# A change to a kernel

A Trainium2 kernel in raw Bass. Each change is traced through the code before it is run; then its result is given, and at the end why.

## The inputs

From the reference program:

~~~python
D_MODEL = 1024
BATCH = 1
SEQ = 1024
DEPTH = 1
GLA_HEADS = 4
GLA_DK = D_MODEL // 2 // GLA_HEADS
GLA_DV = D_MODEL // GLA_HEADS
GLA_RANK = 16
GLA_TAU = 16.0
GLA_CHUNK = 64
CONV_WIDTH = D_MODEL
CONV_K = 3
N_EXPERTS = 32
TOP_K = 4
D_FF = D_MODEL
SWIGLU_LIMIT = 7.0
SWIGLU_ALPHA = 1.702
EPS = 1e-6
QK_W = GLA_HEADS * GLA_DK
V_W = GLA_HEADS * GLA_DV
SPLITS = (QK_W, QK_W, V_W, V_W, GLA_RANK, CONV_WIDTH, CONV_WIDTH, CONV_WIDTH, D_MODEL, D_MODEL)
IN_PROJ_W = sum(SPLITS)
kernel_name = "hybrid_gla_shortconv_moe_block"
_drawn_inputs = setup_inputs
def setup_inputs(seed: int = 0) -> dict:
    key = jax.random.key(seed)
    ks = jax.random.split(key, 20)
    f32 = jnp.float32
    L, D, E, F = DEPTH, D_MODEL, N_EXPERTS, D_FF
    def nrm(k, shape, scale):
        return jax.random.normal(k, shape, f32) * scale
    return {
        "x": nrm(ks[0], (BATCH, SEQ, D), 1.0),
        "g_mix": 1.0 + nrm(ks[1], (L, D), 0.02),
        "w_in": nrm(ks[2], (L, D, IN_PROJ_W), D ** -0.5),
        "w_alpha_up": nrm(ks[3], (L, GLA_RANK, QK_W), GLA_RANK ** -0.5),
        "b_alpha": nrm(ks[4], (L, QK_W), 0.1),
        "g_gla": 1.0 + nrm(ks[5], (L, GLA_HEADS, GLA_DV), 0.02),
        "w_conv": nrm(ks[6], (L, CONV_K, CONV_WIDTH), CONV_K ** -0.5),
        "w_branch_a": nrm(ks[7], (L, V_W, D), V_W ** -0.5),
        "w_branch_b": nrm(ks[8], (L, CONV_WIDTH, D), CONV_WIDTH ** -0.5),
        "w_out": nrm(ks[9], (L, D, D), D ** -0.5),
        "g_ffn": 1.0 + nrm(ks[10], (L, D), 0.02),
        "w_router": nrm(ks[11], (L, D, E), D ** -0.5),
        "b_router": nrm(ks[12], (L, E), 0.01),
        "w_gate_up": nrm(ks[13], (L, E, D, 2 * F), D ** -0.5),
        "b_gate_up": nrm(ks[14], (L, E, 2 * F), 0.02),
        "w_down": nrm(ks[15], (L, E, F, D), F ** -0.5),
        "b_down": nrm(ks[16], (L, E, D), 0.02),
        "g_final": 1.0 + nrm(ks[17], (D,), 0.02),
    }
def setup_inputs(seed=0):
    import zlib
    import numpy as np
    out = dict(_drawn_inputs(seed))
    spreads = {}
    factors = {'b_gate_up': 5.851, 'b_down': 6.732, 'g_final': 2.873}
    for name, (base, spread) in spreads.items():
        noise = np.random.default_rng([zlib.crc32(name.encode()), seed]).standard_normal(out[name].shape)
        drawn = base * np.exp(spread * noise) if base else spread * noise
        out[name] = __import__('jax').numpy.asarray(drawn.astype(out[name].dtype))
    for name, factor in factors.items():
        out[name] = (out[name] * factor).astype(out[name].dtype)
    return out
~~~

## The kernel

This version passes the check below. Parts that the changes do not touch are left out, as marked.

~~~python
import math
from contextlib import ExitStack
import numpy as np
import concourse.bass as bass
from concourse import mybir
F32 = mybir.dt.float32
F32R = mybir.dt.float32r
BF16 = mybir.dt.bfloat16
I32 = mybir.dt.int32
U32 = mybir.dt.uint32
ALU = mybir.AluOpType
ACT = mybir.ActivationFunctionType
AX = mybir.AxisListType
P = 128
D = 1024
S = 1024
KT = D // P
TT = S // P
HEADS = 4
# ... lines 20 to 23 left out
CHUNK = 64
CONV_K = 3
E = 32
TOP_K = 4
F = 1024
# ... lines 29 to 48 left out
NG = 4
SPILL = P // NG
# ... lines 51 to 53 left out
EX = E + 1
XROWS = S + P
NW = 512
MP = 12
GU = 8
WS = 4
RS = 12
OPEN = 8
ORDER = [(m, 0) for m in range(4, 10)] + [(m, 1) for m in range(4)] + [(10, 0), (11, 0)]
TAIL = (0, 1, 2, 3, 4, 5, 10, 11)
# ... lines 64 to 67 left out
EARLY = 5
SEVEN = 7
LIGHTS = 2
FIRST_SEVEN = 3 * PANELS + LIGHTS
CC, CX, CB, GATE_PANEL = range(4)
SEVEN_ORDER = [(CC, 0), (CX, 0), (GATE_PANEL, 2), (CB, 0), (GATE_PANEL, 3), (CC, 1), (CX, 1), (GATE_PANEL, 4), (CB, 1),
# ... lines 74 to 79 left out
PARTS = (0, 2, 3)
# ... lines 81 to 116 left out
        rows = slice(half * KT // 2, (half + 1) * KT // 2)
# ... lines 118 to 136 left out
        both = self.hi[:, slot // 2].rearrange("p k n -> p (k n)")
# ... lines 138 to 156 left out
def norm_and_transpose(nc, x, g_mix, w_in, w_alpha_up, b_alpha, cst, h_hi, h_lo, alpha_lr, v, w_up, b_up, up_loaded,
                       ring, spare):
    w_view = panel_view(w_in)
    with ExitStack() as ctx:
        def sb(name, shape, dt=F32):
            return ctx.enter_context(nc.sbuf_tensor(f"n_{name}", shape, dt))
        def sem(name):
            return ctx.enter_context(nc.semaphore(f"n_{name}"))
# ... lines 165 to 173 left out
        turned = [ctx.enter_context(nc.psum_tensor(f"n_turned{s}", [P, D], F32)) for s in range(2)]
# ... lines 175 to 219 left out
            def step(ins):
                nonlocal n
                n += 1
                ins.then_inc(made, 1)
                pool.wait_ge(made, n)
# ... lines 225 to 415 left out
def project_qkv(nc, w_in, cst, h_hi, h_lo, alpha_lr, w_up, b_up, up_loaded, mag, soft, v, qk, decay, ring):
    w_view = panel_view(w_in)
    with ExitStack() as ctx:
        def sem(name):
            return ctx.enter_context(nc.semaphore(f"q_{name}"))
        log_a = decay
        banks = [ctx.enter_context(nc.psum_tensor(f"q_bank{b}", [P, 512], F32)) for b in range(RB)]
# ... lines 423 to 554 left out
def attend_and_project(nc, w_in, w_conv, w_branch_b, g_gla, cst, h_hi, h_lo, v, v_r, qk, qk_r, decay, decay_r, work,
                       work_r, ring, banks, gates, o_rows, r_rows, signals):
    w_view = panel_view(w_in)
    with ExitStack() as ctx:
        def sb(name, shape, dt=F32):
            return ctx.enter_context(nc.sbuf_tensor(f"c_{name}", shape, dt))
        def sem(name):
            return ctx.enter_context(nc.semaphore(f"c_{name}"))
# ... lines 563 to 574 left out
        up, down, tail = take(HEADS, P), take(HEADS, P), take(HEADS, P)
# ... lines 576 to 601 left out
        banks = banks + [ctx.enter_context(nc.psum_tensor(f"c_bank{b}", [P, 512], F32)) for b in range(RB, 2 * RB)]
        p_scores, p_turn, p_out, p_gate = banks[0], banks[1], banks[2:4], banks[6:8]
# ... lines 604 to 811 left out
        def _(dve):
# ... lines 813 to 866 left out
            def step(ins):
                nonlocal steps
                steps += 1
                ins.then_inc(t_step, 1)
                dve.wait_ge(t_step, steps)
# ... lines 872 to 933 left out
            def finish(z, r, bank, other, read, nth):
                kind, c = SEVEN_ORDER[z]
# ... lines 936 to 944 left out
            def multiply(z, r, value):
                kind, c = SEVEN_ORDER[z]
# ... lines 947 to 955 left out
            for z in range(SEVENS):
                kind, c = SEVEN_ORDER[z]
                bank = 4 * ((FIRST_SEVEN + z) % 2)
# ... lines 959 to 1014 left out
        def _(pe):
            x_hi, x_lo = (lambda k: h_hi[:, k]), (lambda k: h_lo[:, k])
# ... lines 1017 to 1029 left out
            def update(i):
# ... lines 1031 to 1034 left out
                for h in range(HEADS):
                    for ch in range(2):
                        rows = slice(ch * CHUNK, (ch + 1) * CHUNK)
                        pe.matmul(p_up[ch][h // 2][:, head_cols(h)], k_tok[rows, h],
                                  v[rows, i, h * DV:(h + 1) * DV], start=True, stop=True).then_inc(updated, 1)
            def output(i):
# ... lines 1041 to 1043 left out
                for h in range(HEADS):
                    out = p_out[h // 2][:, head_cols(h)]
                    pe.matmul(out, scores[:, h], v[:, i, h * DV:(h + 1) * DV], start=True, stop=False,
                              skip_group_check=True)
                    pe.matmul(out[0:CHUNK], qk[:, h, i * P:i * P + CHUNK], state[:, 0, h], start=False, stop=False,
                              skip_group_check=True)
                    pe.wait_ge(stated, 2 * HEADS * i + (h + 1))
                    pe.matmul(out[CHUNK:P], qk[:, h, i * P + CHUNK:(i + 1) * P], state[:, 1, h], start=False, stop=True,
                              skip_group_check=True).then_inc(out_done, 1)
# ... lines 1053 to 1089 left out
            for z in range(SEVENS):
                bank, m = 4 * ((FIRST_SEVEN + z) % 2), SEVEN * z
# ... lines 1092 to 1136 left out
def join_branches(nc, w_branch_a, w_branch_b, w_out, cst, h_hi, m_lo, mix, v, m_hi, qk, qk_r, decay, decay_r, work, work_r,
                  ring, banks, gates, r_rows, signals, cleared):
    with ExitStack() as ctx:
        def sem(n):
            return ctx.enter_context(nc.semaphore(f"j_{n}"))
# ... lines 1142 to 1144 left out
        turned = [ctx.enter_context(nc.psum_tensor(f"j_turned{s}", [P, D], F32)) for s in range(2)]
# ... lines 1146 to 1148 left out
        silu_loaded, gated = [sem(f"silu_loaded{s}") for s in range(EARLY)], sem("gated")
        transposed, a_hi_done, a_lo_done = sem("transposed"), sem("a_hi_done"), sem("a_lo_done")
        m_hi_done = sem("m_hi_done")
        ready, taken, mixed = sem("ready"), sem("taken"), sem("mixed")
# ... lines 1153 to 1259 left out
        def _(pe):
            def turn(i):
# ... lines 1262 to 1265 left out
                for k in range(KT):
                    tr = pe.transpose(turned[i % 2][:, k * P:(k + 1) * P], v[:, i, k * P:(k + 1) * P],
# ... lines 1268 to 1288 left out
            for n in range(A, O):
# ... lines 1290 to 1292 left out
                for j in range(4):
                    if n == A and j < 2:
                        early, late = (3, 6) if j == 0 else (2, 4)
                        channel(n, j, a_hi, a_lo, kts=range(0, early))
                        turn(4 + 2 * j)
                        channel(n, j, a_hi, a_lo, kts=range(early, late))
                        turn(5 + 2 * j)
                        channel(n, j, a_hi, a_lo, kts=range(late, KT))
                    else:
                        if n == A and j == 2:
                            pe.wait_ge(a_lo_done, TT)
# ... lines 1304 to 1310 stand in the diff
        def sem(n):
            return ctx.enter_context(nc.semaphore(f"g_{n}"))
# ... lines 1313 to 1333 left out
        count, first, upto = sb("count", [EX, 1]), sb("first", [EX, 2]), sb("upto", [EX, 1])
# ... lines 1335 to 1349 left out
        m_hi_done, m_lo_done, ready, taken = sem("m_hi_done"), sem("m_lo_done"), sem("ready"), sem("taken")
# ... lines 1351 to 1355 left out
        chain, shifted, expd = sem("chain"), sem("shifted"), sem("expd")
        constant, counted, shared, summed = sem("constant"), sem("counted"), sem("shared"), sem("summed")
# ... lines 1358 to 1363 stand in the diff
        block = ctx.enter_context(nc.Block())
        O, END = 10 * PANELS, 11 * PANELS
        LAST, HERE, AHEAD, BEHIND = TT * (PANELS - 1), KT // 2, 2, 5
        @block.sync
        def _(sp):
# ... lines 1369 to 1377 left out
            for quarter in PARTS:
                held_by = slice(E * quarter, E * (quarter + 1))
                sp.dma_start(b_raw[held_by, 0:2 * F], b_gate_up).then_inc(b_loaded, 16)
                sp.dma_start(b_raw[held_by, 2 * F:3 * F], b_down).then_inc(b_loaded, 16)
# ... lines 1382 to 1395 left out
            for i in range(TT):
                sp.wait_ge(taken, LAST + i + 1)
                sp.dma_start(y_rows[i * P:(i + 1) * P, :], x2[:, i]).then_inc(finished, 16)
                if i == TT - 1:
                    for m in range(2, 4):
                        load_panel(sp, w_gate_up, w_down, raw, signals.raw_loaded, m, 0)
# ... lines 1402 to 1407 stand in the diff
            sp.wait_ge(finished, 16 * (TT + 2))
            sp.wait_ge(sent, 16 * TT * TOP_K)
        @block.gpsimd
        def _(pool):
            n = 0
            def step(ins):
                nonlocal n
                n += 1
                ins.then_inc(listed, 1)
                pool.wait_ge(listed, n)
            pool.memset(b_raw[E:2 * E, :], 0.0).then_inc(b_cleared, 1)
# ... lines 1419 to 1424 left out
            pool.sem_inc(blanked, 1)
# ... lines 1426 to 1436 left out
            step(pool.memset(count[upon, :], float(2 * E * ROOM)))
# ... lines 1438 to 1443 left out
            step(pool.memset(limits[0:1, 0, 0:1], -1.0))
# ... lines 1445 to 1450 stand in the diff
                step(pool.iota(row_i[:, :, a, 0], pattern=[[0, TT]], base=0, channel_multiplier=times))
                step(pool.iota(row_i[:, :, a, 1], pattern=[[times * P, TT]], base=0, channel_multiplier=0))
            step(pool.tensor_copy(row_b[:, :, :, :], row_i[:, :, :, :]))
            pool.sem_inc(constant, 1)
            pool.wait_ge(b_loaded, 32 * len(PARTS))
            step(pool.tensor_scalar(b_raw[:, F:2 * F], b_raw[:, F:2 * F], 1.0, None, ALU.add))
            step(pool.tensor_copy(b_split[:, :], b_raw[:, :]))
# ... lines 1458 to 1461 left out
            pool.sem_inc(biased, 1)
            pool.wait_ge(cleared, 16 * E * ROOM // (P * P))
# ... lines 1464 to 1528 left out
        def _(dve):
            done = 0
            def step(ins):
                nonlocal done
                done += 1
                ins.then_inc(chain, 1)
                dve.wait_ge(chain, done)
# ... lines 1536 to 1654 left out
            before = first[:, 0:1]
# ... lines 1656 to 1690 left out
        def _(pe):
            o_hi, o_lo = (lambda k: m_hi[:, k]), (lambda k: m_lo[:, k])
            def turn(i):
# ... lines 1694 to 1696 left out
                for k in range(KT):
                    tr = pe.transpose(turned[i % 2][:, k * P:(k + 1) * P], x2[:, i, k * P:(k + 1) * P],
# ... lines 1699 to 1775 left out
            for k in range(KT):
                tr = pe.transpose(turned[0][:, k * P:(k + 1) * P], xg[:, k * P:(k + 1) * P], cst["ident"][:, :])
                if k % 4 == 3:
                    tr.then_inc(signals.x_turned, 1)
class Signals:
    def __init__(self, nc, ctx):
        def sem(n):
            return ctx.enter_context(nc.semaphore(f"m_{n}"))
# ... lines 1784 to 1792 left out
        self.panel_done = opened("panel_done")
        self.gate_done = opened("gate_done")
        self.gated = opened("gated")
        self.taken = opened("taken")
# ... lines 1797 to 1799 left out
        self.alo = opened("alo")
# ... lines 1801 to 1810 left out
        self.s_turned = opened("s_turned")
        self.s_copied = opened("s_copied")
        self.xs_turned = opened("xs_turned")
        self.xs_copied = opened("xs_copied")
        self.s_stored = opened("s_stored")
        self.waits_met = opened("waits_met")
        self.rows_in = opened("rows_in")
        self.spill_in = opened("spill_in")
        self.in_listed = [sem(f"in_listed{x}") for x in range(2)]
# ... lines 1820 to 1831 stand in the diff
    with ExitStack() as ctx:
        def sb(n, shape, dt=F32):
# ... lines 1834 to 1836 left out
        w_hi, w_lo = sb("w_hi", [P, WS, 2, 2, NW], F32R), sb("w_lo", [P, WS, 2, 2, NW], F32R)
        a_hi, a_lo = sb("a_hi", [P, KT, P], F32R), sb("a_lo", [P, KT, P], F32R)
        xs, a_s = sb("xs", [P, KT, SPILL]), sb("a_s", [P, KT, SPILL])
# ... lines 1840 to 1842 left out
        gate_s, act_s = sb("gate_s", [P, P]), sb("act_s", [P, 2, P])
# ... lines 1844 to 1850 left out
        p_gate, p_lin = [psum(f"gate{j}") for j in range(2)], [psum(f"lin{j}") for j in range(2)]
        p_y = [psum(f"y{b}") for b in range(2)]
        p_turn, p_spill = psum("turn"), psum("spill")
# ... lines 1854 to 1883 left out
        def count(t, p):
            return MP * t + (OPEN + p + 7)
        @block.sync
        def _(sp):
            last = last_super(sp)
            held = registers(sp)
            def body(t, positions):
                hb, nb, _, e_next = about(sp, held, t)
                _, e = place_of(sp, held, t)
                for p in positions:
                    m, later = ORDER[p]
                    if m >= GU:
                        sp.wait_ge(signals.s_dn, 4 * nb + (OPEN + m - (MP - 1)))
                    elif later:
                        sp.wait_ge(signals.s_gu, GU * nb + (m + 1) * hb + OPEN)
                    else:
                        sp.wait_ge(signals.s_gu, GU * nb + (OPEN + m - (GU - 1)))
# ... lines 1901 to 1906 stand in the diff
            for m in range(GU, MP):
                load_panel(sp, w_gate_up, w_down, raw, signals.raw_loaded, m, 0)
            body(0, [p for p in range(MP) if ORDER[p][1]])
            with sp.Fori(1, last) as t:
                body(t, range(MP))
            body(last, TAIL)
            hb, nb, _, _ = about(sp, held, last)
            sp.wait_ge(signals.wlo, count(last, 0))
            sp.sem_inc(signals.waits_met, 1)
            sp.wait_ge(signals.s_gu, GU * nb + 5 * hb + OPEN)
            sp.sem_inc(signals.waits_met, 1)
            sp.dma_start(g[:, :], g_final.partition_broadcast(P)).then_inc(g_loaded, 16)
# ... lines 1919 to 1923 left out
            sp.sem_inc(signals.waits_met, 1)
# ... lines 1925 to 1934 left out
        def _(pool):
            last = last_super(pool)
            here, ahead, gone = registers(pool, "here"), registers(pool, "ahead"), registers(pool, "gone")
            def list_slots(to, signal, row, second):
                pool.dma_start(to[:, 0, :], slot_rows[bass.ds(row, P), 0:2]).then_inc(signal[0], 16)
                with pool.If(second > 0):
# ... lines 1941 to 1954 stand in the diff
                        .then_inc(signals.gathered[1], 16)
            def gather_done(n, second, between):
                pool.wait_ge(signals.gathered[0], 16 * n + 16)
                pool.sem_inc(signals.rows_in, 1)
                with pool.If(second > 0):
                    pool.wait_ge(signals.gathered[1], 16 * between + 16)
                    pool.sem_inc(signals.waits_met, 1)
                pool.sem_inc(signals.spill_in, 1)
            def scatter(t, hb, nb):
                pool.wait_ge(signals.y_stored, 2 * t + (OPEN + 2))
                pool.sem_inc(signals.waits_met, 1)
# ... lines 1966 to 1969 left out
                with pool.If(hb > 0):
                    pool.wait_ge(signals.s_stored, OPEN + nb + 1)
                    pool.sem_inc(signals.waits_met, 1)
# ... lines 1973 to 1976 left out
            def scatter_done(t, hb, nb):
                pool.wait_ge(signals.added[0], 16 * t + 16)
                pool.sem_inc(signals.waits_met, 1)
                with pool.If(hb > 0):
                    pool.wait_ge(signals.added[1], 16 * nb + 16)
                    pool.sem_inc(signals.waits_met, 1)
                pool.sem_inc(signals.scattered, 1)
            def body(t, first=False):
                hb, nb, _, _ = about(pool, here, t)
                row, _ = place_of(pool, here, t)
                second, before, later, _ = about(pool, ahead, t + 2)
# ... lines 1988 to 2001 stand in the diff
            pool.indirect_dma_start(out=xs_g[:, :], out_offset=None, in_=h_quarters,
                                    in_offset=bass.IndirectOffsetOnAxis(ap=slot_in[:, 1, 0:1], axis=0)) \
                .then_inc(signals.first_spill, 16)
            pool.wait_ge(signals.gathered[0], 16)
            pool.sem_inc(signals.rows_in, 1)
            pool.wait_ge(signals.first_spill, 16)
            first_second, _, second, _ = about(pool, here, 0)
# ... lines 2009 to 2017 stand in the diff
            list_slots(slot_in, signals.in_listed, row, second)
# ... lines 2019 to 2026 left out
            pool.sem_inc(signals.waits_met, 1)
# ... lines 2028 to 2030 left out
            with pool.If(hb > 0):
                pool.wait_ge(signals.out_listed[1], 16 * NG * nb + 16 * NG)
                pool.sem_inc(signals.waits_met, 1)
# ... lines 2034 to 2036 left out
            second, _, _, _ = about(pool, ahead, last + 2)
            between = spills_between(pool, ahead, last + 2)
# ... lines 2039 to 2057 left out
        def _(act):
# ... lines 2059 to 2065 left out
            def x_split(r, n):
                act.wait_ge(signals.x_turned, 2 * n + (OPEN + r + 1))
                act.copy(x_hi[:, 4 * r:4 * r + 4].rearrange("p k c -> p (k c)"),
                         (p_gate[0], p_lin[0])[r][:, :]).then_inc(signals.xhi, 1)
            def sigmoid(j, t):
                act.wait_ge(signals.gate_done, 2 * t + (OPEN + j + 1))
                act.wait_ge(signals.activated, 2 * t + (OPEN + j))
                act.activation(gate_t[:, :], p_gate[j][:, :], ACT.Gelu_apprx_sigmoid).then_inc(signals.gated, 1)
# ... lines 2074 to 2079 left out
            def a_split(j, t):
                act.wait_ge(signals.turned, 2 * t + (OPEN + j + 1))
                act.copy(a_hi[:, 4 * j:4 * j + 4].rearrange("p k c -> p (k c)"), p_turn[:, :]).then_inc(signals.ahi, 1)
# ... lines 2083 to 2089 stand in the diff
                act.wait_ge(signals.out_listed[0], 16 * t + 16)
                act.wait_ge(signals.panel_done, at)
                for b in range(2):
                    act.activation(y_out[:, b * NW:(b + 1) * NW], p_y[b][:, :], ACT.Copy,
                                   scale=f32(slot_out[:, 0, 1:2])).then_inc(signals.y_stored, 1)
                with act.If(hb > 0):
                    act.wait_ge(signals.out_listed[1], 16 * NG * nb + 16 * NG)
                    act.wait_ge(signals.s_dn, 4 * nb + (OPEN + 4))
                    act.wait_ge(signals.s_gu, GU * nb + 4 * hb_next + (OPEN + GU))
                    act.activation(ys_out[:, :], s_y, ACT.Copy,
                                   scale=f32(slot_out[:, 1, 1:2])).then_inc(signals.s_stored, 1)
            def root(i, rows):
                if i:
                    act.wait_ge(squared, i)
                act.activation(junk[:, :], rows, ACT.Square, accum_out=stat[:, 0, i:i + 1]).then_inc(squared, 1)
# ... lines 2105 to 2125 left out
            def body(t, tail=False):
                hb, nb, hb_next, _ = about(act, held, t)
# ... lines 2128 to 2173 left out
        def _(dve):
# ... lines 2175 to 2180 left out
            def pick_expert(a, t, signal):
                dve.tensor_scalar(pick[:, a, :], cst["base"][:, :].to_broadcast([P, P]),
                                  expert_f[:, bass.ds(t, 1)], None, ALU.is_equal).then_inc(signal, 1)
            def x_split(r, n):
                dve.wait_ge(signals.xhi, 2 * n + (OPEN + r + 1))
                dve.tensor_tensor(x_lo[:, 4 * r:4 * r + 4].rearrange("p k c -> p (k c)"),
                                  (p_gate[0], p_lin[0])[r][:, :],
                                  f32(x_hi[:, 4 * r:4 * r + 4].rearrange("p k c -> p (k c)")),
                                  ALU.subtract).then_inc(signals.xlo, 1)
            def xs_copy(hb, nb):
                with dve.If(hb > 0):
# ... lines 2192 to 2198 stand in the diff
                dve.wait_ge(signals.turned, 2 * t + (OPEN + j - 1))
                dve.tensor_scalar(act_t[:, j], p_lin[j][:, :], 1.0 + LIMIT, 1.0 - LIMIT, ALU.min, ALU.max) \
                    .then_inc(signals.taken, 1)
                dve.wait_ge(signals.gated, 2 * t + (OPEN + j + 1))
                dve.wait_ge(signals.taken, 2 * t + (OPEN + j + 1))
                dve.scalar_tensor_tensor(out=act_t[:, j], in0=gate_t[:, :], scalar=GATE_MAX,
                                         in1=act_t[:, j], op0=ALU.min, op1=ALU.mult).then_inc(signals.activated, 1)
            def s_activate(j, hb, nb):
                with dve.If(hb > 0):
                    dve.wait_ge(signals.s_gu, GU * nb + (OPEN + 4 * j + 4))
                    dve.wait_ge(signals.s_turned, 2 * nb + (OPEN + j - 1))
# ... lines 2210 to 2213 left out
                    dve.scalar_tensor_tensor(out=act_s[:, j], in0=gate_s[:, :], scalar=GATE_MAX,
                                             in1=act_s[:, j], op0=ALU.min, op1=ALU.mult).then_inc(signals.s_activated, 1)
# ... lines 2216 to 2220 left out
            def body(t, tail=False):
                hb, nb, hb_next, _ = about(dve, held, t)
                for p in range(MP):
                    if p == 1:
                        dve.wait_ge(signals.panel_done, count(t, 4 - MP))
# ... lines 2226 to 2230 left out
                    if p == 3 and not tail:
                        x_split(0, t + 1)
                        dve.wait_ge(signals.panel_done, count(t, 0))
                        pick_expert(0, t + 1, signals.picked_gu)
                    if p == 4 and not tail:
                        x_split(1, t + 1)
                    if p == 4:
# ... lines 2238 to 2249 stand in the diff
                        split(ORDER[TAIL[p + WS]][0], p + WS, count(t, p + WS))
                if tail:
# ... lines 2252 to 2260 left out
            def last_rows(t, hb, nb):
                dve.wait_ge(signals.s_gu, GU * nb + GU * hb + OPEN)
                dve.sem_inc(signals.waits_met, 1)
                for a in range(NG):
                    group = slice(SPILL * a, SPILL * (a + 1))
# ... lines 2266 to 2307 left out
            dve.sem_inc(signals.wlo, 2)
# ... lines 2309 to 2316 left out
        def _(pe):
            def x_turn(n):
                pe.wait_ge(signals.rows_in, n + (OPEN + 1))
                for r, bank in enumerate((p_gate[0], p_lin[0])):
                    for k in range(4):
                        tr = pe.transpose(bank[:, k * P:(k + 1) * P], xg[:, (4 * r + k) * P:(4 * r + k + 1) * P],
                                          cst["ident"][:, :])
                    tr.then_inc(signals.x_turned, 1)
# ... lines 2325 to 2331 stand in the diff
                pe.wait_ge(signals.activated, 2 * t + (OPEN + j + 1))
                for b in range(4):
                    tr = pe.transpose(p_turn[:, b * P:(b + 1) * P], act_t[:, j, b * P:(b + 1) * P],
                                      cst["ident"][:, :])
                tr.then_inc(signals.turned, 1)
# ... lines 2337 to 2341 left out
            def products(m, p, half, out, signal=None, weights=split_weights):
                left_hi, left_lo = (a_hi, a_lo) if m >= GU else (x_hi, x_lo)
                for k in range(2):
                    kt = 2 * (m % 4) + k
                    right_hi, right_lo = weights(m, p, k, half)
                    pe.matmul(out, left_hi[:, kt], right_hi, start=False, stop=False, skip_group_check=True)
                    pe.matmul(out, left_hi[:, kt], right_lo, start=False, stop=False, skip_group_check=True)
                    mm = pe.matmul(out, left_lo[:, kt], right_hi, start=False, stop=kt == KT - 1,
                                   skip_group_check=True)
                if signal is not None:
# ... lines 2352 to 2362 stand in the diff
                if m == GU:
                    bias(p_y[0][:, :], 1, 2 * F)
                    bias(p_y[1][:, :], 1, 2 * F + NW)
                products(m, p, 0, p_y[0][:, :])
                products(m, p, 1, p_y[1][:, :], signals.panel_done)
# ... lines 2368 to 2381 left out
            def s_down(m):
                if m == GU:
                    for g in range(NG):
                        pe.matmul(s_y[SPILL * g:SPILL * (g + 1), :], pick[:, 1, 0:SPILL],
                                  b_split[:, 2 * F + 256 * g:2 * F + 256 * g + 256], start=True, stop=False,
                                  skip_group_check=True)
                for k in range(2):
                    for g in range(NG):
                        mm = pe.matmul(s_y[SPILL * g:SPILL * (g + 1), :], a_s[:, 2 * (m - GU) + k],
                                       raw[:, raw_slot(m), k, g // 2, 256 * (g % 2):256 * (g % 2) + 256], start=False,
                                       stop=m == MP - 1 and k == 1, skip_group_check=True)
                mm.then_inc(signals.s_dn, 1)
# ... lines 2394 to 2400 stand in the diff
                    m, later = ORDER[p]
                    if tail and later:
                        m = None
                    at = TAIL.index(p) if tail and p in TAIL else p
                    if m is not None:
                        pe.wait_ge(signals.wlo, count(t, at))
                    if p == 0:
                        pe.wait_ge(signals.xs_copied, nb + hb + OPEN)
                    if p == 4:
                        pe.wait_ge(signals.picked_dn, t + (OPEN + 1))
                        pe.wait_ge(signals.alo, 2 * t + (OPEN + 1))
                        pe.wait_ge(signals.y_stored, 2 * t + OPEN)
# ... lines 2413 to 2418 stand in the diff
                    if m is not None and m >= GU:
                        down(m, at)
                    elif m is not None:
                        gate_up(m, at)
                    if p == 1:
                        pe.wait_ge(signals.alo, 2 * t + OPEN)
# ... lines 2425 to 2429 left out
                    if p == 5:
                        with pe.If(hb > 0):
                            pe.wait_ge(signals.s_copied, 2 * nb + (OPEN + 1))
                            pe.wait_ge(signals.s_taken, 2 * nb + (OPEN + 1))
                            pe.wait_ge(signals.s_stored, nb + OPEN)
                            s_down(8)
                            s_down(9)
                            for later in range(4, GU):
                                s_gate_up(later)
                    if p == 6:
# ... lines 2440 to 2448 stand in the diff
                            s_down(10)
                            s_down(11)
                    if p == 11 and not tail:
                        with pe.If(hb_next > 0):
                            pe.wait_ge(signals.xs_copied, nb + hb + (OPEN + 1))
                            pe.wait_ge(signals.s_taken, 2 * nb + 2 * hb + OPEN)
                            pe.wait_ge(signals.s_stored, nb + OPEN)
                            for first in range(4):
# ... lines 2457 to 2462 stand in the diff
            last = last_super(pe)
            held = registers(pe)
            first_second = about(pe, held, 0)[0]
            pe.wait_ge(signals.first_spill, 16)
            xs_turn(first_second)
# ... lines 2468 to 2470 left out
            pe.wait_ge(signals.panel_done, OPEN + 4)
            pe.sem_inc(signals.panel_done, 2)
            with pe.If(first_second > 0):
                pe.wait_ge(signals.xs_copied, OPEN + 1)
# ... lines 2475 to 2478 left out
            body(last, tail=True)
            pe.wait_ge(matched, NG)
            with pe.If(about(pe, held, last)[0] > 0):
                pe.wait_ge(s_squared, 1)
                pe.matmul(p_gate[0][:, 0:1], same_row[:, :], s_stat[:, 0:1], start=True, stop=True) \
# ... lines 2484 to 2489 stand in the diff
    for half in range(2):
        if m < GU:
            src = gu_view[bass.ds(e, 1), :, 2 * (m % 4) + half, :, m // 4, :]
            src = src.rearrange("a p g n -> p (a g) n")
        else:
            src = dn_view[bass.ds(e, 1), :, 2 * (m - GU) + half, :, :]
            src = src.rearrange("a p b n -> p (a b) n")
        sp.dma_start(raw[:, raw_slot(m), half], src).then_inc(raw_loaded[raw_slot(m)], 16)
# ... lines 2498 to 2505 left out
def decoder_block(nc, x, g_mix, w_in, w_alpha_up, b_alpha, g_gla, w_conv, w_branch_a, w_branch_b, w_out,
                  g_ffn, w_router, b_router, w_gate_up, b_gate_up, w_down, b_down, g_final, out):
    gates = nc.dram_tensor("gates", (P, 2 * KT, S), F32, kind="Internal").ap()
    r_rows = nc.dram_tensor("r_rows", (P, TT, KT, P), F32, kind="Internal").ap()
    o_rows = nc.dram_tensor("o_rows", (P, TT, V_W), F32, kind="Internal").ap()
# ... lines 2511 to 2516 stand in the diff
        cst = {"ident": sb(whole, "ident", [P, P]), "iota": sb(whole, "iota", [P, P]),
# ... lines 2518 to 2520 left out
        raw = sb(whole, "raw", [P, RS, 2, 2, NW])
# ... lines 2522 to 2524 left out
        def late(name, shape, dt=F32):
            return whole.enter_context(nc.sbuf_tensor(name, shape, dt, side="right"))
        with ExitStack() as mixer:
            cst["before"] = sb(mixer, "before", [P, P], BF16)
            cst["ones16"] = sb(mixer, "ones16", [P, P], BF16)
            x2, h_hi = twins(nc, mixer, "h_hi", [P, KT, S])
            with ExitStack() as dense:
# ... lines 2532 to 2544 left out
                banks = [dense.enter_context(nc.psum_tensor(f"c_bank{b}", [P, 512], F32)) for b in range(RB)]
# ... lines 2546 to 2549 left out
            late("edge", [P, P // 2])
            x_hi, x_lo = late("x_hi", [P, KT, P], F32R), late("x_lo", [P, KT, P], F32R)
# ... lines 2552 to 2563 stand in the diff
    import concourse.bacc as bacc
    from concourse.bass_utils import run_bass_kernel_spmd
# ... lines 2566 to 2588 left out
~~~

## The check

Each version is built for the chip and then run in the instruction-level simulator with its race detector on. The run must end, and the outputs must be finite and agree with the reference within bounds. A version can fail by a data race, a semaphore race, a deadlock, NaN or inf, wrong values, a read of memory that it has not written, or a refusal by the build. The simulator fills memory that was never written with NaN and refuses most reads of bytes that still belong to an earlier tile.

## Change 1, to the kernel above

~~~diff
--- before.py
+++ after.py
@@ -1304,7 +1304,7 @@
                         channel(n, j, a_hi, a_lo)
 def output_and_route(nc, x, w_out, g_ffn, w_router, b_router, b_gate_up, b_down, w_gate_up, w_down, h_rows, y_rows,
                      slot_rows, cst, x2, mix, m_hi, m_lo, ring, now, where, expert_f, b_split, raw, slot_in, xg, xs_g,
-                     x_hi, x_lo, signals):
+                     x_hi, x_lo, b_parts, bias_rows, bias_ones, signals):
     with ExitStack() as ctx:
         def sb(n, shape, dt=F32):
             return ctx.enter_context(nc.sbuf_tensor(f"g_{n}", shape, dt))
@@ -1358,6 +1358,7 @@
         split_up, planned = sem("split_up"), sem("planned")
         logits_read, picked, ranked, seats_read = sem("logits_read"), sem("picked"), sem("ranked"), sem("seats_read")
         slotted, sent = sem("slotted"), sem("sent")
+        parts_stored = sem("parts_stored")
         biased, keyed, selected = sem("biased"), sem("keyed"), sem("selected")
         first_summed, first_listed = sem("first_summed"), sem("first_listed")
         stored, finished = [sem(f"stored{s}") for s in range(HT)], sem("finished")
@@ -1402,6 +1403,14 @@
                 if i < TT - 2:
                     sp.wait_ge(normed, i + 1)
                     sp.dma_start(h_rows[i * P:(i + 1) * P, :], ht[:, i % HT]).then_inc(stored[i % HT], 16)
+                if i == 0:
+                    sp.wait_ge(biased, 1)
+                    for n, quarter in enumerate(PARTS):
+                        sp.dma_start(b_parts[n], b_split[E * quarter:E * (quarter + 1), 0:2 * F]) \
+                            .then_inc(parts_stored, 16)
+                if i == 2:
+                    sp.wait_ge(parts_stored, 16 * len(PARTS))
+                    load_biases(sp, b_parts, bias_rows, signals.bias_in, 0)
             for i in range(TT - 2, TT):
                 sp.wait_ge(normed, i + 1)
                 sp.dma_start(h_rows[i * P:(i + 1) * P, :], ht[:, i % HT]).then_inc(stored[i % HT], 16)
@@ -1445,6 +1454,7 @@
             step(pool.memset(terms[upon, :], 0.0))
             step(pool.memset(terms[upon, 4 * W:], -1.0))
             step(pool.memset(ones[:, :], 1.0))
+            step(pool.memset(bias_ones[:, :], 1.0))
             for quarter in range(NG):
                 step(pool.memset(quarter_f[SPILL * quarter:SPILL * (quarter + 1), :], float(quarter)))
             for a, times in enumerate((1, NG)):
@@ -1820,12 +1830,13 @@
         self.out_listed = [sem(f"out_listed{x}") for x in range(2)]
         self.gathered = [sem(f"gathered{x}") for x in range(2)]
         self.first_spill = sem("first_spill")
+        self.bias_in = sem("bias_in")
         self.o_loaded = sem("o_loaded")
         self.gate_stored = [sem(f"gate_stored{s}") for s in range(2)]
         self.stream_stored = [sem(f"stream_stored{s}") for s in range(3)]
         self.added = [sem(f"added{x}") for x in range(2)]
 def experts(nc, w_gate_up, w_down, h_rows, y_rows, slot_rows, cst, now, where, expert_f, b_split, raw, w_first, x_hi,
-            x_lo, slot_in, xg, xs_g, signals, g_final, out):
+            x_lo, slot_in, xg, xs_g, b_parts, bias_rows, bias_ones, signals, g_final, out):
     h_quarters = h_rows.rearrange("r (g c) -> (r g) c", g=NG)
     y_quarters = y_rows.rearrange("r (g c) -> (r g) c", g=NG)
     out_quarters = out.rearrange("r (g c) -> (r g) c", g=NG)
@@ -1901,6 +1912,9 @@
                     sp.sem_inc(signals.waits_met, 1)
                     sp.wait_ge(signals.wlo, count(t, p - MP))
                     load_panel(sp, w_gate_up, w_down, raw, signals.raw_loaded, m, e_next if later else e)
+                if positions is not TAIL:
+                    sp.wait_ge(signals.panel_done, count(t, 6 - MP))
+                    load_biases(sp, b_parts, bias_rows, signals.bias_in, e_next)
             for m in range(4, GU):
                 load_panel(sp, w_gate_up, w_down, raw, signals.raw_loaded, m, 0)
             sp.wait_ge(signals.panel_done, OPEN + 2)
@@ -1941,14 +1955,17 @@
                     for g in range(NG):
                         pool.dma_start(to[SPILL * g:SPILL * (g + 1), 1, :],
                                        slot_rows[bass.ds(row + P, SPILL), 2 + 2 * g:4 + 2 * g]).then_inc(signal[1], 16)
-            def gather(n, second, between):
+            def gather(n):
                 pool.wait_ge(signals.in_listed[0], 16 * n)
                 pool.sem_inc(signals.waits_met, 1)
                 pool.indirect_dma_start(out=xg[:, :], out_offset=None, in_=h_rows[:, :],
                                         in_offset=bass.IndirectOffsetOnAxis(ap=slot_in[:, 0, 0:1], axis=0)) \
                     .then_inc(signals.gathered[0], 16)
+            def gather_spill(second, between, before):
                 with pool.If(second > 0):
                     pool.wait_ge(signals.in_listed[1], 16 * NG * between + 16 * NG)
+                    pool.sem_inc(signals.waits_met, 1)
+                    pool.wait_ge(signals.xs_turned, OPEN + before)
                     pool.sem_inc(signals.waits_met, 1)
                     pool.indirect_dma_start(out=xs_g[:, :], out_offset=None, in_=h_quarters,
                                             in_offset=bass.IndirectOffsetOnAxis(ap=slot_in[:, 1, 0:1], axis=0)) \
@@ -1988,14 +2005,14 @@
                 between = spills_between(pool, ahead, t + 2)
                 later_row, _ = place_of(pool, ahead, t + 3)
                 pool.wait_ge(signals.x_turned, 2 * t + (OPEN + 4))
-                pool.wait_ge(signals.xs_turned, OPEN + before)
                 pool.sem_inc(signals.waits_met, 1)
-                gather(t + 2, second, between)
+                gather(t + 2)
                 if first:
                     pool.sem_inc(signals.scattered, 1)
                 else:
                     scatter_done(t - 1, *about(pool, gone, t - 1)[0:2])
                 list_slots(slot_out, signals.out_listed, row, hb)
+                gather_spill(second, between, before)
                 gather_done(t + 2, second, between)
                 list_slots(slot_in, signals.in_listed, later_row, later)
                 scatter(t, hb, nb)
@@ -2009,9 +2026,9 @@
             row, _ = place_of(pool, ahead, 1)
             list_slots(slot_in, signals.in_listed, row, second)
             pool.wait_ge(signals.x_turned, OPEN + 2)
-            pool.wait_ge(signals.xs_turned, OPEN + first_second)
             pool.sem_inc(signals.waits_met, 1)
-            gather(1, second, 0)
+            gather(1)
+            gather_spill(second, 0, first_second)
             gather_done(1, second, 0)
             second, _, _, _ = about(pool, ahead, 2)
             row, _ = place_of(pool, ahead, 2)
@@ -2083,7 +2100,7 @@
             def as_copy(j, hb, nb):
                 with act.If(hb > 0):
                     act.wait_ge(signals.s_turned, 2 * nb + (OPEN + j + 1))
-                    act.copy(a_s[:, 4 * j:4 * j + 4].rearrange("p k c -> p (k c)"), p_turn[:, 0:P]) \
+                    act.copy(a_s[:, 4 * j:4 * j + 4].rearrange("p k c -> p (k c)"), p_turn[:, 2 * P:3 * P]) \
                         .then_inc(signals.s_copied, 1)
             def store(t, hb, nb, hb_next, at):
                 act.wait_ge(signals.scattered, t + (OPEN + 1))
@@ -2192,7 +2209,7 @@
                     dve.wait_ge(signals.s_gu, GU * nb + OPEN)
                     dve.wait_ge(signals.xs_turned, nb + (OPEN + 1))
                     dve.tensor_copy(xs[:, :, :].rearrange("p (g c) t -> p g c t", g=NG),
-                                    p_lin[1][:, 0:256].rearrange("p (c g t) -> p g c t", c=2, g=NG)) \
+                                    p_turn[:, 0:2 * P].rearrange("p (c g t) -> p g c t", c=2, g=NG)) \
                         .then_inc(signals.xs_copied, 1)
             def activate(j, t, at):
                 dve.wait_ge(signals.panel_done, at)
@@ -2238,12 +2255,11 @@
                         activate(1, t, count(t, 3))
                     if p == 7:
                         s_activate(1, hb, nb)
-                    if p == 7 and not tail:
-                        xs_copy(hb_next, nb + hb)
                     if p == 8:
                         a_split(1, t)
                     if p == 10 and not tail:
                         activate(0, t + 1, count(t, 9))
+                        xs_copy(hb_next, nb + hb)
                     if not tail:
                         split(ORDER[(p + WS) % MP][0], p + WS, count(t, p + WS))
                     elif p + WS < len(TAIL):
@@ -2325,7 +2341,7 @@
             def xs_turn(hb):
                 with pe.If(hb > 0):
                     for c in range(2):
-                        tr = pe.transpose(p_lin[1][:, c * P:(c + 1) * P], xs_g[:, c * P:(c + 1) * P],
+                        tr = pe.transpose(p_turn[:, c * P:(c + 1) * P], xs_g[:, c * P:(c + 1) * P],
                                           cst["ident"][:, :])
                     tr.then_inc(signals.xs_turned, 1)
             def a_turn(j, t):
@@ -2352,11 +2368,13 @@
                     mm.then_inc(signal, 1)
             def bias(out, a, c):
                 pe.matmul(out, pick[:, a, :], b_split[:, c:c + NW], start=True, stop=False, skip_group_check=True)
+            def gate_up_biases():
+                for group, bank in enumerate((p_gate[0], p_gate[1], p_lin[0], p_lin[1])):
+                    rows = slice(SPILL * group, SPILL * group + len(PARTS))
+                    pe.matmul(bank[:, :], bias_ones[rows, :], bias_rows[rows, :], start=True, stop=False,
+                              skip_group_check=True)
             def gate_up(m, p, weights=split_weights):
                 j = m // 4
-                if m % 4 == 0:
-                    bias(p_gate[j][:, :], 0, NW * j)
-                    bias(p_lin[j][:, :], 0, F + NW * j)
                 products(m, p, 0, p_gate[j][:, :], signals.gate_done if m % 4 == 3 else None, weights)
                 products(m, p, 1, p_lin[j][:, :], signals.panel_done, weights)
             def down(m, p):
@@ -2394,7 +2412,8 @@
             def s_turn(j, hb, nb):
                 with pe.If(hb > 0):
                     pe.wait_ge(signals.s_activated, 2 * nb + (OPEN + j + 1))
-                    pe.transpose(p_turn[:, 0:P], act_s[:, j], cst["ident"][:, :]).then_inc(signals.s_turned, 1)
+                    pe.transpose(p_turn[:, 2 * P:3 * P], act_s[:, j], cst["ident"][:, :]) \
+                        .then_inc(signals.s_turned, 1)
             def body(t, tail=False):
                 hb, nb, hb_next, _ = about(pe, held, t)
                 for p in range(MP):
@@ -2413,6 +2432,10 @@
                     if p == 6 and not tail:
                         pe.wait_ge(signals.xlo, 2 * t + (OPEN + 4))
                         pe.wait_ge(signals.picked_gu, t + (OPEN + 2))
+                        pe.wait_ge(signals.gated, 2 * t + (OPEN + 2))
+                        pe.wait_ge(signals.taken, 2 * t + (OPEN + 2))
+                        pe.wait_ge(signals.bias_in, 16 * NG * t + 32 * NG)
+                        gate_up_biases()
                     if p == 10:
                         pe.wait_ge(signals.alo, 2 * t + (OPEN + 2))
                         s_turn(1, hb, nb)
@@ -2440,9 +2463,10 @@
                         pe.wait_ge(signals.alo, 2 * t + (OPEN + 1))
                         pe.wait_ge(signals.s_copied, 2 * nb + hb + OPEN)
                         a_turn(1, t)
-                        if not tail:
-                            pe.wait_ge(signals.spill_in, t + (OPEN + 1))
-                            xs_turn(hb_next)
+                    if p == 9 and not tail:
+                        pe.wait_ge(signals.alo, 2 * t + (OPEN + 2))
+                        pe.wait_ge(signals.spill_in, t + (OPEN + 1))
+                        xs_turn(hb_next)
                     if p == 11:
                         with pe.If(hb > 0):
                             pe.wait_ge(signals.s_copied, 2 * nb + (OPEN + 2))
@@ -2457,6 +2481,8 @@
                                 s_gate_up(first)
             pe.wait_ge(signals.picked_gu, OPEN + 1)
             pe.wait_ge(signals.xlo, OPEN + 2)
+            pe.wait_ge(signals.bias_in, 16 * NG)
+            gate_up_biases()
             for m in range(2):
                 pe.wait_ge(signals.wlo, OPEN + m + 1)
                 gate_up(m, m, first_weights)
@@ -2484,6 +2510,11 @@
                     .then_inc(s_totalled, 1)
 def raw_slot(m):
     return (m + 8) % MP if m >= 4 else (8, 10, 9, 11)[m]
+def load_biases(sp, b_parts, bias_rows, bias_in, e):
+    for group in range(NG):
+        rows = slice(SPILL * group, SPILL * group + len(PARTS))
+        src = b_parts[:, bass.ds(e, 1), NW * group:NW * (group + 1)].rearrange("n a c -> n (a c)")
+        sp.dma_start(bias_rows[rows, :], src).then_inc(bias_in, 16)
 def load_panel(sp, w_gate_up, w_down, raw, raw_loaded, m, e):
     gu_view = w_gate_up.rearrange("e (k p) (g j n) -> e p k g j n", p=P, g=2, j=2)
     dn_view = w_down.rearrange("e (k p) (b n) -> e p k b n", p=P, b=2)
@@ -2511,6 +2542,7 @@
     h_rows = nc.dram_tensor("h_rows", (XROWS, D), F32, kind="Internal").ap()
     slot_rows = nc.dram_tensor("slot_rows", (E * ROOM, SLOT), I32, kind="Internal").ap()
     y_rows = nc.dram_tensor("y_rows", (XROWS, D), F32, kind="Internal").ap()
+    b_parts = nc.dram_tensor("b_parts", (len(PARTS), E, 2 * F), BF16, kind="Internal").ap()
     with ExitStack() as whole:
         def sb(ctx, name, shape, dt=F32):
             return ctx.enter_context(nc.sbuf_tensor(name, shape, dt))
@@ -2552,12 +2584,13 @@
             now, where = late("now", [P, W, 4], I32), late("where", [P, W, 4], I32)
             expert_f, b_split = late("expert_f", [P, W]), late("b_split", [P, 3 * F], BF16)
             slot_in, xg, xs_g = late("slot_in", [P, 2, 2], I32), late("xg", [P, D]), late("xs_g", [P, D // NG])
+            bias_rows, bias_ones = late("bias_rows", [P, NW], BF16), late("bias_ones", [P, P], BF16)
             clear_signals(nc, cleared)
             output_and_route(nc, x, w_out, g_ffn, w_router, b_router, b_gate_up, b_down, w_gate_up, w_down, h_rows, y_rows,
                              slot_rows, cst, x2, mix, m_hi, h_lo, ring, now, where, expert_f, b_split, raw, slot_in, xg,
-                             xs_g, x_hi, x_lo, signals)
+                             xs_g, x_hi, x_lo, b_parts, bias_rows, bias_ones, signals)
         experts(nc, w_gate_up, w_down, h_rows, y_rows, slot_rows, cst, now, where, expert_f, b_split, raw, m_hi, x_hi,
-                x_lo, slot_in, xg, xs_g, signals, g_final, out)
+                x_lo, slot_in, xg, xs_g, b_parts, bias_rows, bias_ones, signals, g_final, out)
 _INS = ["x", "g_mix", "w_in", "w_alpha_up", "b_alpha", "g_gla", "w_conv", "w_branch_a", "w_branch_b", "w_out",
         "g_ffn", "w_router", "b_router", "w_gate_up", "b_gate_up", "w_down", "b_down", "g_final"]
 def kernel(**inputs):
~~~

### Trace

**Step 1. Hunks in order.**
- `output_and_route` gains `b_parts`, `bias_rows`, `bias_ones` and the semaphore `parts_stored`. SP stores three parts of `b_split` to DRAM at i == 0 and loads expert 0's biases at i == 2.
- Pool memsets `bias_ones`.
- `Signals` gains `bias_in`.
- SP's `body` loads the next biases after `panel_done`.
- Pool's `gather` splits into `gather` and `gather_spill`; the `xs_turned` wait moves into the latter's If.
- `as_copy` and `s_turn` move to `p_turn[:, 2P:3P]`.
- `xs_turn` and `xs_copy` move from `p_lin[1]` to `p_turn[:, 0:2P]`.
- DVE's `xs_copy` moves from p == 7 to p == 10; PE's `xs_turn` moves from p == 6 to p == 9.
- The biases of four banks come from `gate_up_biases`, K = 3 at partitions 0, 32, 64, 96, issued in the prologue and at p == 6.
- `load_biases`, the DRAM tensor and two late SBUF tiles (1 KiB and 256 B per partition) are added.

**Step 2. Bias data.** PARTS is (0, 2, 3), so `b_parts[n]` receives partitions 0..31, 64..95 and 96..127 of `b_split`, columns 0:2048. SP waits `biased`, which Pool raises after the split. The load waits `parts_stored` at 48, the full count of three DMAs. Group g fetches columns 512g..512g+511: gate 0, gate 1, linear 0, linear 1, matching the bank order `(p_gate[0], p_gate[1], p_lin[0], p_lin[1])`. The old columns were `NW * j` and `F + NW * j`, so the same values arrive. The +1 on the linear half is already added to `b_raw[:, F:2 * F]` before the split. The lines that form the residual parts are left out.

**Step 3. Operand legality.** `bias_ones[rows, :]` is [3,128] bf16 and `bias_rows[rows, :]` is [3,512] bf16, both starting at the same partition of 0/32/64/96, which the Trainium skill's TensorE page gives as row tile starts. Each output is one bank of 512 fp32. Different row tiles can run at once, but here each writes its own bank. Products that follow use all 128 rows, so they share row groups with every bias tile.

**Step 4. When may the four banks be overwritten?** ORDER puts m = 4..7 of t at p 0..3, m = 8, 9 at p 4, 5, m = 0..3 of t+1 at p 6..9. At p == 6 of body 0 the banks hold j = 1 of super 0 and the transposed x of super 1.
- `gated >= OPEN + 2` and `taken >= OPEN + 2` close the reads of `p_gate[1]`, `p_lin[1]`.
- `xlo >= OPEN + 4` closes the second x split, hence both readers of `p_gate[0]`, `p_lin[0]`.

The j = 1 groups then stay open until p 0..3 of the next body. `xs_turn` no longer touches `p_lin[1]`, so no printed matmul clears those bits in between.

**Step 5. `bias_in` counts.** The first load gives 64, matching the prologue wait 16·4. SP's body 0 loads super 1, total 128; PE body 0 waits 0 + 128. Body t waits 64t + 128, matched by SP's body t. SP's overwrite wait is `count(t, 6 - MP)`: for t = 0, 8 + 1 = 9, the first m = 0 panel, issued after the prologue biases. For t = 1 it is 12 + 8 − 6 + 7 = 21, and p 6 of body 0 ends at 8 + 6 + 7 = 21. PE matmuls complete in program order, so the biases before that panel are read. The tail makes no load and no wait. Later loads cannot satisfy an earlier wait, since they are held behind the panel that follows that wait.

**Step 6. Does Pool's move deadlock?** Pool body t waits `x_turned`, gathers, finishes the earlier scatter, lists slots, then in the If waits `xs_turned >= OPEN + before`. For super t+2, that needs the spills through t+1, made by PE body t at p == 9. PE needs `spill_in >= t + OPEN + 1` there, which Pool gave in body t−1 (the prologue for t = 0). PE's p == 9 needs `alo` 2t+2 from DVE's p == 8. DVE's `xs_copy` at p == 10 comes after the splits that PE needs for p 10, 11, 0 and 1 (DVE p 6 to 9). No cycle appears in the printed lines.

**Step 7. `p_turn` before p == 9.** `a_turn(1, t)` fills all 512 columns at p == 6. `xs_turn` at p == 9 waits `alo >= 2t + OPEN + 2`, so DVE's `a_split(1)` is done; its wait on `ahi` is in unprinted lines. `s_copied >= 2nb + hb + OPEN` at p == 6 closes `as_copy(0)`. The start of `xs_turn` is clean as printed.

**Step 8. `p_turn` after p == 9.** Take hb = 1 and hb_next = 1, two adjacent supers with spills. With 4096 choices over 32 experts the mean load is 128 rows, so spills are ordinary, though adjacency depends on the data and the unprinted super order. PE order: `xs_turn(hb_next)` writes columns 0:256 and raises `xs_turned`; then p == 10 waits `wlo` and `alo`, and `s_turn(1, hb, nb)` waits only `s_activated >= 2nb + OPEN + 2` before writing columns 256:384 of the same bank. DVE at p == 10 runs `activate(0, t+1)`, then `xs_copy` waits `s_gu >= 8(nb+hb) + OPEN` and `xs_turned`, and reads columns 0:256 on all partitions.

Is the write ordered with that read? `s_activated` comes from DVE p == 7, before `xs_copy`. `wlo` for p 10 comes from DVE p == 6. `alo` comes from DVE p == 8. The first printed PE wait on the new `xs_copied` is at p == 11, `nb + hb + (OPEN + 1)`, after `s_turn(1)`. In the other direction, `xs_copy` waits neither `s_turned` nor `s_copied`; `s_gu` was met by p == 5. Nothing orders them.

**Step 9. Does disjoint columns save it?** The skill's PSUM page says two engines on one bank and quadrant collide even at disjoint columns, with reads against reads included. So ACT's `as_copy(1)` reading 256:384 beside DVE's `xs_copy` is a second unordered pair; neither printed side waits on the other. Formerly `xs_copy` read `p_lin[1]`, a different bank. The kernel's own `store` waits `s_gu` for the next super's 4 panels before reading `s_y`, consistent with keeping a shared bank to one engine.

**Step 10. End of round.** `a_turn(0, t+1)` comes after p == 0's `xs_copied` wait and p == 11's `s_copied`, so whole-bank overwrites are ordered. SBUF growth is 1.25 KiB with no total available; the semaphore total cannot be formed either.

**Step 11. Weighing.** Bias values, counts and gathers hold. The remaining fault is the shared `p_turn` bank: PE's `s_turn(1)` write, and ACT's `as_copy(1)` read, against DVE's `xs_copy` read, unordered when adjacent supers spill. Byte ranges are disjoint, so finite values would likely be right if the check looked only at bytes. The forecast is a bank conflict reported as a data race.

Verdict before the run: it fails with a data race (chance of passing: 32 in 100).

### Result

The version failed with a data race.

~~~text
PsumBankConflict: PSUM bank conflict (core 0): DVE READ(m_turn) and the earlier PE WRITE(m_turn) both use PSUM bank 6, partitions 0-31, and nothing orders them: the earlier instruction is PE instruction #5300 and engine DVE is only synchronized with PE instructions through #5299.
Prior Instruction I-12395 :  PE Matmult wait:S[m_s_activated]>=R[PE_tmp_12392] out=[dt.float32@m_turn_set+256:[[512, 128], [1, 128]]] in=[dt.float32@ident_set:[[128, 128], [1, 128]], dt.float32@m_act_s_set+128:[[256, 128], [1, 128]]] start_tensor_calc=True stop_tensor_calc=True is_transpose=True tile_size=(128, 128) tile_position=(0, 0)  update:S[m_s_turned]++1
Current Instruction I-11723 : DVE TensorCopy wait:S[m_xs_turned]>=R[DVE_tmp_11720] out=[dt.float32@m_xs_set:[[256, 128], [1, 256]]] in=[dt.float32@m_turn_set:[[512, 128], [32, 4], [128, 2], [1, 32]]]  update:S[m_xs_copied]++1
~~~

## Trying a fix

Steps 8 and 9 found this fault: `s_turn(1)`, matmul I-12395, writes `m_turn` columns 256:384 as PE #5300, while `xs_copy`, I-11723, reads columns 0:256 of bank 6, ordered only through #5299. The repair can order `xs_copy` after `s_turn(1)` and `as_copy(1)`; `s_copied` covers both.

~~~diff
--- before.py
+++ after.py
@@ -2208,4 +2208,5 @@
                 with dve.If(hb > 0):
                     dve.wait_ge(signals.s_gu, GU * nb + OPEN)
+                    dve.wait_ge(signals.s_copied, 2 * nb + OPEN)
                     dve.wait_ge(signals.xs_turned, nb + (OPEN + 1))
                     dve.tensor_copy(xs[:, :, :].rearrange("p (g c) t -> p g c t", g=NG),
~~~

At p == 10 `xs_copy` receives `nb + hb`, so its new wait counts both spill copies of every super through t; with no spill, or in the prologue, it is already met. `s_turn(1)` needs DVE work only through p == 8. The next use of the bank follows `xs_copied`. The risk is a cycle through unprinted ACT lines before `as_copy(1)`, or a second hidden fault; no space is added. Passing is likely. Chance of passing: 77 in 100.

The patched version passed the check.

The run confirms that the wait closes the reported pair and that the unprinted ACT lines hold no cycle through it, though not on a chip. The patch cures the fault: `s_copied` follows `s_turned`, so both spill accesses precede the read. It takes away the overlap of `xs_copy` with `s_turn(1)` and `as_copy(1)`, and the bank rule allows no such overlap. A PE wait on `xs_copied` before `s_turn(1)` is another place.

## Why change 1 failed

The rule that decides is bank × quadrant, from the Trainium skill's PSUM page: two engines need an order there even where their columns are disjoint. Before the change `xs_copy` read `p_lin[1]`, another bank than the one that `s_turn` wrote and `as_copy` read, so `xs_copy` needed no order against those two accesses.

By the Trainium skill a chip would be harmed when the accesses overlap: `PSUM_COLLISION`, wrong reads. On a chip: not run.

The trace in hindsight. The forecast was right. Step 8 decided it, naming the reported pair, and step 9 supplied the bank rule. The message settles that adjacent supers do spill with these inputs, which step 8 left to the data. Step 10 rests on the left-out place of `a_turn(0, ...)`, and step 7 on the left-out `ahi` wait. Step 9's second pair, `as_copy(1)` on ACT beside `xs_copy`, is not in the message; the patched version orders it too, because `xs_copy` now waits on `s_copied`. The counts in step 5 (9, 21, 128) recompute.

To carry over. When a transpose result moves into a PSUM bank that other engines already use, list every access to that bank that can run between its write and the wait on its copy, and demand an order for each pair of accesses by different engines that share a 32-partition quadrant, reads against reads included, even when the columns are disjoint.
